# A change to a kernel

A Trainium2 kernel in raw Bass. Each change is traced through the code before it is run; then its result is given, and at the end why.

## The inputs

From the reference program:

~~~python
D_MODEL = 2048
BATCH = 1
SEQ = 256
DEPTH = 1
CONV_WIDTH = D_MODEL // 2
CONV_K = 3
HEAD_DIM = 128
ATTN_WIDTH = D_MODEL // 2
N_HEADS = ATTN_WIDTH // HEAD_DIM
D_FF = 4 * D_MODEL
BLOCK_Q = 128
EPS = 1e-6
SPLIT_SIZES = (CONV_WIDTH, CONV_WIDTH, CONV_WIDTH,
               ATTN_WIDTH, ATTN_WIDTH, ATTN_WIDTH,
               N_HEADS, D_MODEL, D_MODEL)
IN_COLS = sum(SPLIT_SIZES)
SPLIT_POINTS = tuple(int(v) for v in np.cumsum(SPLIT_SIZES)[:-1])
ATTN_WIDTH_2 = D_MODEL // 2
ATTN_HEAD_DIM = 128
N_ATTN_HEADS = ATTN_WIDTH_2 // ATTN_HEAD_DIM
SSM_WIDTH = D_MODEL - ATTN_WIDTH_2
SSM_HEAD_DIM = 64
N_SSM_HEADS = SSM_WIDTH // SSM_HEAD_DIM
N_SSM_GROUPS = 2
SSM_HEADS_PER_GROUP = N_SSM_HEADS // N_SSM_GROUPS
D_STATE = 128
SSM_CONV = 4
SSM_CHUNK = 256
SSM_CONV_CH = SSM_WIDTH + 2 * N_SSM_GROUPS * D_STATE
MOBA_BLOCK = 256
MOBA_TOPK = 3
MOBA_Q_CHUNK = 32
REL_BUCKETS = 32
REL_MAX_DIST = 128
FFN_DIM = 5632
FFN_CONV = 3
_drawn_inputs = setup_inputs
def setup_inputs(seed=0):
    out = dict(first_inputs(seed))
    for name, value in second_inputs(seed + 1).items():
        if name != "x":
            out[name + "_2"] = value
    return out
def setup_inputs(seed=0):
    import zlib
    import numpy as np
    out = dict(_drawn_inputs(seed))
    spreads = {}
    factors = {'g_mix': 2.786,
     'b_gate': 8.0,
     'g_mlp': 3.231,
     'g_final': 2.797,
     'b_ada_2': 3.964,
     'norm_mix_g_2': 3.108,
     'rel_bias_2': 3.818,
     'attn_norm_g_2': 5.19,
     'conv_ssm_b_2': 32.357,
     'd_skip_2': 196.433,
     'ssm_norm_g_2': 5.956,
     'norm_ffn_g_2': 3.938,
     'conv_ffn_b_2': 21.662}
    for name, (base, spread) in spreads.items():
        noise = np.random.default_rng([zlib.crc32(name.encode()), seed]).standard_normal(out[name].shape)
        drawn = base * np.exp(spread * noise) if base else spread * noise
        out[name] = __import__('jax').numpy.asarray(drawn.astype(out[name].dtype))
    for name, factor in factors.items():
        out[name] = (out[name] * factor).astype(out[name].dtype)
    return out
~~~

## The kernel

This version passes the check below. Parts that the changes do not touch are left out, as marked.

~~~python
from collections import namedtuple
from contextlib import ExitStack
import numpy as np
import concourse.bass as bass
from concourse import mybir
from concourse.alu_op_type import AluOpType as ALU
F32 = mybir.dt.float32
F32R = mybir.dt.float32r
ACT = mybir.ActivationFunctionType
AX_X = mybir.AxisListType.X
P = 128
T = 256
# ... lines 13 to 18 left out
SSM_HEADS = 16
# ... lines 20 to 42 left out
IDENT_AT, LEOL_AT, SPARE_AT, MASK_AT, FLIP_AT, CONST_N = 0, 128, 512, 768, 1152, 1280
GROUP1 = 2 * FF_BLOCKS
GROUP2 = 2 * FFN_BLOCKS + NC
STREAM = [("gate", 16), ("conv_in", 16), ("conv_mul", 8), ("v", 8), ("qk", 16), ("gate2", 16), ("branch", 16), ("mix", 16),
          ("ff", FF_GROUPS * GROUP1), ("in2", 20), ("heads", 3 * N_HEADS), ("out2", 16),
          ("ffn", FFN_GROUPS * GROUP2)]
PAIR0, _n = {}, 0
for _name, _size in STREAM:
    PAIR0[_name] = _n
    _n += _size // 2
ADA0 = {"gate": 0, "conv_in": 10, "v": 26, "qk": 32, "mix": 48, "ff": 64}
NORMS = ["n1", "n2", "n3", "n3b", "ng0", "ng1", "na", "n4", "n5"]
NTH = {_name: _i + 1 for _i, _name in enumerate(NORMS)}
CHUNKS = {"h%d" % (_i + 1): NC * _i for _i in range(4)}
HEAD_SLOTS = 3 * N_HEADS
TAPS = {"conv_mul": 0, "in2_conv": 24, "up": 24 + 3 * CONV_CH}
# ... lines 59 to 65 stand in the diff
        ctx.enter_context(nc.sbuf_tensor("arena", [P, NC * 2 * T + Z_BLOCKS * T + 8], F32))
        placed = {}
        def sb(name, shape, dt=F32):
            placed[name] = (nc.sbuf_base + 31) // 32 * 32
            return ctx.enter_context(nc.sbuf_tensor(name, shape, dt))
        def rounded(name, shape, over, at):
            return nc.alloc_sbuf_tensor_at(name, shape, F32R, offset=placed[over] + 4 * at)
        sems = {}
        def sem(name):
            if name not in sems:
                sems[name] = ctx.enter_context(nc.semaphore(name.replace(".", "_")))
            return sems[name]
        U = nc.alloc_sbuf_tensor_at("U", [P, NC, 2 * T], F32R, offset=base)
        G = nc.alloc_sbuf_tensor_at("G", [P, NC, 2, T], F32, offset=base)
        Z = nc.alloc_sbuf_tensor_at("Z", [P, Z_BLOCKS, T], F32, offset=base + NC * 2 * T * 4)
# ... lines 81 to 87 left out
        c_rows = [Z[:, 40:44, :].rearrange("p a t -> p (a t)"), Z[:, 32:36, :].rearrange("p a t -> p (a t)")]
        vec = sb("vec", [P, VEC_N])
        con = sb("con", [P, CONST_N])
        ones = sb("ones", [P, P])
# ... lines 92 to 94 left out
        scratch = sb("scratch", [P, 3072])
        small = sb("small", [P, 496])
# ... lines 97 to 104 left out
        wf_raw = scratch[:, 2816:2944].rearrange("p (k n) -> p k n", k=NC)
        wdt_raw = scratch[:, 2560:2816].rearrange("p (k n) -> p k n", k=NC)
        rel = sb("rel", [REL_BUCKETS + 1, 8])
        relhot = Z[0:REL_BUCKETS + 1, 36:38, :].rearrange("p a t -> p (a t)")[:, 0:REL_W]
        relrow = Z[0:8, 38:40, :].rearrange("p a t -> p (a t)")[:, 0:REL_W]
        bank = [ctx.enter_context(nc.psum_tensor(f"bank{i}", [P, 512], F32)) for i in range(8)]
        std = bank[4][:, T:2 * T]
        ident = con[:, IDENT_AT:IDENT_AT + P]
        LEOL = con[:, LEOL_AT:LEOL_AT + 384]
        LEO, LE = LEOL[:, 0:256], LEOL[:, 0:128]
        GT = con[:, SPARE_AT + P:SPARE_AT + 2 * P]
# ... lines 116 to 118 left out
        def V(name, i=0, n=1):
            return vec[:, bass.ds(VEC_AT[name] + i, n)]
        def work(i):
            return scratch[:, i * T:(i + 1) * T]
        half = [work(0), work(1)]
        total = [work(2), work(3)]
        gate_total = [work(2), work(6)]
        wide = [work(4), work(5)]
        narrow_rows = scratch[0:32, 1024:1536]
        conv = [work(6), work(7)]
        half2 = [work(8), work(9)]
        sig = [work(10), work(11)]
        c_sigs = [scratch[:, 1024:2048], scratch[:, 2048:3072]]
        adaf = ada_w[:, :, :].rearrange("p a b -> p (a b)")
# ... lines 133 to 150 stand in the diff
        ssg = work(9)
        R_group, ss_group = [R2, work(9)], [work(2), work(3)]
        bank_of_sum = {"n3b": 7, "ng0": 3, "ng1": 5}
        def flat(ap):
            return ap.rearrange("p a t -> p (a t)")
        def zb(i, n=1):
            return flat(Z[:, bass.ds(i, n), :])
        def xb(i, n=1):
            return flat(X[:, bass.ds(i, n), :])
        def ob(buf, i, part):
            return flat(buf[:, bass.ds(i, 1), part * T:(part + 1) * T])
        block = ctx.enter_context(nc.Block())
        def piece(sp, pair, s, tiles, tile_pair, first=False):
            if not first:
                sp.wait_ge(sem("w_split"), 4 * pair + s + 1)
            cols = tiles.shape[2]
            lo, up = (0, PIECE) if s % 2 == 0 else (PIECE, cols)
            if cols < 2 * PIECE:
                cut = (cols // P + 1) // 2 * P
                lo, up = (0, cut) if s % 2 == 0 else (cut, cols)
            src = tiles[bass.ds(2 * tile_pair + s // 2, 1), :, lo:up].rearrange("a p c -> (a p) c")
# ... lines 172 to 176 left out
        def cast_high0(act, A, slot):
            act.wait_ge(sem("w_landed%d" % slot), 16)
            A(w_hi[:, slot, :], w_raw[:, slot, :], ACT.Copy).then_inc(sem("w_high"), 1)
        def load_c_row(engine, n):
            engine.dma_start(c_rows[n], bass.AP(t["c_row"].tensor, n * ADA_K, [[0, P], [1, ADA_K]]))\
                .then_inc(sem("c_landed"), 16)
        def ssm_y(dve, STT, j):
            dve.wait_ge(sem("ssm.out"), 2 * j + 2)
            STT(zb(2 * j), zb(2 * j), V("d_skip", j), bank[5][:, 0:256], ALU.mult, ALU.add)\
                .then_inc(sem("ssm.y"), 1)
        @block.sync
        def _(sp):
# ... lines 189 to 216 left out
            for n, (m, size) in enumerate(OUT_PARTS):
                sp.wait_ge(sem("final.out"), n + 1)
                sp.dma_start(t["out"][:, m:m + size, :], Z[:, m:m + size, :]).then_inc(sem("out_stored"), 16)
            sp.wait_ge(sem("out_stored"), 16 * len(OUT_PARTS))
        @block.tensor
        def _(pe):
            def mm(out, lhsT, rhs, start, stop):
                return nc.tensor.matmul(out, lhsT, rhs, start=start, stop=stop, skip_group_check=True)
# ... lines 225 to 273 left out
            def sum_squares(name, source=None):
# ... lines 275 to 282 left out
                mm(out[:, 0:T], ones[:, :], squares, True, True).then_inc(sem("norm.summed"), 1)
# ... lines 284 to 287 left out
            for b in range(2):
                last = mm(bank[6][:, b:b + 1], ss[:, b * P:(b + 1) * P], ones[:, 0:1], b == 0, True)
# ... lines 290 to 292 left out
            def narrow(w, rows, nth):
                pe.wait_ge(sem("wn_split"), nth)
                for k in range(NC):
                    last = mm(bank[5][0:rows, :], w[:, k, :], H[:, k, :], k == 0, k == NC - 1)
                last.then_inc(sem("soft.rows"), 1)
            def turn_narrow(heads, nth):
                pe.wait_ge(sem("soft.copied"), nth)
                pe.wait_ge(sem("sel_ready"), 2)
                sel = small[0:2 * heads, SEL_AT[heads]:SEL_AT[heads] + heads]
# ... lines 302 to 312 left out
            mm(bank[5][0:40, 0:128], log_cols[:, 0, :], LE, True, False)
            mm(bank[5][0:40, 128:384], log_cols[:, 0, :], LEO, False, False)
            mm(bank[5][0:40, 256:384], log_cols[:, 1, :], LE, False, True).then_inc(sem("f.summed"), 1)
# ... lines 316 to 319 left out
            def attention(name, tl, k_step, k0, v0, fill, out_sem, out0, ahead):
                def scores(h):
# ... lines 322 to 325 left out
                    q, k = tl.qs[h % 2], zb(k0 + k_step * h)
# ... lines 327 to 337 left out
                def turn_probs(h):
# ... lines 339 to 341 left out
                    for b in range(3):
                        last = nc.tensor.transpose(bank[6][:, b * P:(b + 1) * P], tl.prob[h % 2][:, b * P:(b + 1) * P], ident)
                    last.then_inc(sem(name + ".p_turned"), 1)
                def mix(h):
# ... lines 346 to 349 left out
                    mm(bank[7][:, 0:256], tl.vtok[h % 2][:, 0:128], tl.probT[h % 2][:, 0:256], True, False)
                    mm(bank[7][:, 128:256], tl.vtok[h % 2][:, 128:256], tl.probT[h % 2][:, 256:384], False, True)\
# ... lines 352 to 363 left out
            pe.wait_ge(sem("f.rows"), 1)
# ... lines 365 to 387 left out
            pe.wait_ge(sem("rel_ones"), 1)
            mm(bank[6][0:8, 0:REL_W], rel[:, :], relhot, True, True).then_inc(sem("rel_made"), 1)
            keep_warm(9)
            sum_squares("n3")
            sum_squares("n3b", "ff")
            keep_warm(14)
            def turn_channels(n):
                b, q = n // 2, n % 2
                if n == 0:
                    pe.wait_ge(sem("in2_conv.out"), 8)
                    pe.wait_ge(sem("ssm.steps"), 2)
                if n >= 2:
                    pe.wait_ge(sem("xdt_ready"), n - 1)
                for j in range(4):
# ... lines 402 to 407 stand in the diff
            narrow(wdt, 32, 2)
            pair_of_units(PAIR0["in2"] + 6, H, NC)
            turn_narrow(16, 2)
            pair_of_units(PAIR0["in2"] + 7, H, NC)
# ... lines 412 to 417 stand in the diff
            def scores(h):
                pe.wait_ge(sem("at2.q"), h + 1)
                pe.wait_ge(sem("at2.k"), h + 1)
                if h:
                    pe.wait_ge(sem("at2.exps"), 2 * h)
                q, k = at2.qs[h % 2], zb(36 + h % 2)
                mm(bank[2][:, 0:128], q[:, 0:128], k[:, 0:128], True, False)
                mm(bank[2][:, 128:384], q[:, 128:256], k, False, False)
                pe.wait_ge(sem("relb_landed%d" % (h % 2)), 16 * (h // 2 + 1))
                mm(bank[2][:, 0:128], flip, relb[h % 2][:, 128:256], False, False)
                mm(bank[2][:, 128:384], flip, relb[h % 2], False, True).then_inc(sem("at2.scores"), 1)
            def turn(h):
                pe.wait_ge(sem("at2.v"), h + 1)
                if h:
# ... lines 432 to 443 left out
                for b in range(3):
                    last = nc.tensor.transpose(bank[6][:, b * P:(b + 1) * P], at2.prob[h % 2][:, b * P:(b + 1) * P], ident)
                last.then_inc(sem("at2.p_turned"), 1)
            def mix(h):
                pe.wait_ge(sem("at2.v_copied"), h + 1)
                pe.wait_ge(sem("at2.p_copied"), h + 1)
                if h:
                    pe.wait_ge(sem("at2.out"), 2 * h)
                mm(bank[7][:, 0:256], at2.vtok[h % 2][:, 0:128], at2.probT[h % 2][:, 0:256], True, False)
                mm(bank[7][:, 128:256], at2.vtok[h % 2][:, 128:256], at2.probT[h % 2][:, 256:384], False, True)\
                    .then_inc(sem("at2.mixed"), 1)
            def state_products():
                pe.wait_ge(sem("in2_conv.out"), CONV_CH)
                pe.wait_ge(sem("rel_made"), 1)
                for grp in range(2):
# ... lines 459 to 471 stand in the diff
                if h == 0:
                    pe.wait_ge(sem("xdt_ready"), 4)
                elif h % 2 == 0:
                    pe.wait_ge(sem("ssm.y"), j)
                o = bank[5][rows:rows + 64, 0:256]
                o2 = bank[5][rows:rows + 64, 128:256]
                w = ssm_w[h % 2]
                mm(o, xd[:, h * 64:(h + 1) * 64], w[:, 0:256], True, False)
                mm(o2, xd[:, 1024 + h * 64:1024 + (h + 1) * 64], w[:, 256:384], False, True).then_inc(sem("ssm.out"), 1)
            def head_slot(i):
                h, what = i // 3, i % 3
                between = None
                if what == 2:
                    between = lambda: scores(h)
                elif what == 0 and i:
                    between = lambda: turn(h - 1)
                unit(PAIR0["heads"] + i // 2, i % 2, H, NC, between=between)
                if what == 0 and i:
                    mix(h - 1)
                if i == 0:
# ... lines 492 to 499 stand in the diff
            for i in range(HEAD_SLOTS):
                head_slot(i)
            def half_unit(pair, slot, half, first=0, end=FIRST_CHUNKS):
                if first == 0:
                    pe.wait_ge(sem("w_split"), CREDIT + 4 * pair + slot + 1)
                for c in range(first, end):
                    k = 8 * half + c
                    if slot == 0:
                        pe.wait_ge(sem("out2.operand"), k + 1)
                    lhs = slice(c * P, (c + 1) * P)
                    start, stop = k == 0, k == NC - 1
                    if c % 2 == 0:
                        mm(bank[slot][:, :], w_hi[:, slot, lhs], B[:, k, :], start, False)
                        last = mm(bank[slot][:, T:2 * T], w_lo[:, slot, lhs], B[:, k, 0:T], False, stop)
# ... lines 514 to 579 left out
        def _(act):
            A = nc.scalar.activation
            def cast_high(pair, par, h):
# ... lines 583 to 585 left out
                A(w_hi[:, slot, :], w_raw[:, slot, :], ACT.Copy).then_inc(sem("w_high"), 1)
            def load_sqrt():
                A(small[:, 16:17], epsb[:, 0:1], ACT.Sqrt)
            def load_sigmoid():
                A(small[:, 16:17], V("g_mix"), ACT.Sigmoid)
            def load_ada(chunk, slot):
                act.wait_ge(sem("ada_acc"), chunk)
                act.dma_start(ada_w[:, slot, :], t["w_ada"][bass.ds(chunk, 1)].rearrange("a p c -> (a p) c"))\
                    .then_inc(sem("ada_landed%d" % slot), 16)
            def take_half(pair, par, scale=1.0, slot=None):
# ... lines 596 to 598 left out
                A(half[par], src[:, T:2 * T], ACT.Copy, scale=scale).then_inc(sem("halves"), 1)
# ... lines 600 to 609 left out
            def first_chunks(i):
                act.wait_ge(sem("x_landed%d" % i), 16)
                for k in range(4 * i, 4 * i + 4):
                    A(H[:, k, 0:T], X[:, k, :], ACT.Copy, scale=V("g_mix", k)).then_inc(sem("h_high"), 1)
# ... lines 614 to 641 left out
            A(small[:, 0:2], bank[6][:, 0:2], ACT.Sqrt, bias=epsb[:, 0:1], scale=1.0 / D).then_inc(sem("n1.stdtok"), 1)
# ... lines 643 to 648 left out
            A(wf[:, :, 0:8], wf_raw, ACT.Copy).then_inc(sem("wn_high"), 1)
# ... lines 650 to 654 left out
            def copy_narrow(rows, nth):
                act.wait_ge(sem("soft.rows"), nth)
                A(narrow_rows[0:rows, :], bank[5][0:rows, :], ACT.Copy).then_inc(sem("soft.copied"), 1)
            copy_narrow(16, 1)
            act.wait_ge(sem("wdt_landed"), 16)
            A(wdt[:, :, 0:16], wdt_raw, ACT.Copy).then_inc(sem("wn_high"), 1)
            for i in range(2):
                for par in range(2):
                    plain(PAIR0["conv_in"] + i, par, ADA0["conv_in"] + 2 * i + par)
                    if 2 * i + par == 2:
                        act.wait_ge(sem("soft.nabs"), 1)
                        A(small[:, 64:80], small[:, 80:96], ACT.Exp).then_inc(sem("soft.exp"), 1)
                        act.wait_ge(sem("soft.exp"), 1)
                        A(small[:, 96:112], small[:, 64:80], ACT.Ln, bias=1.0).then_inc(sem("soft.ln"), 1)
            act.wait_ge(sem("con_landed"), 32)
            act.wait_ge(sem("sel_ready"), 4)
            A(ident_r[:, :], ident, ACT.Copy).then_inc(sem("con_rounded"), 1)
            A(MASK_r[:, :], MASK, ACT.Copy).then_inc(sem("con_rounded"), 1)
# ... lines 673 to 676 left out
            A(decay_rows[:, :], bank[5][0:40, 0:384], ACT.Copy).then_inc(sem("f.rows_high"), 1)
            with act.Fori(0, 4) as i:
                for par in range(2):
# ... lines 680 to 682 left out
                    A(ob(B, 2 * i + par, 0), wide[par], ACT.Copy).then_inc(sem("conv_mul.high"), 1)
# ... lines 684 to 691 left out
            def attention(name, tl, q0, q_step, fill, ahead):
                def scale_q(h):
                    if h >= 2:
                        act.wait_ge(sem(name + ".scores"), h - 1)
                    A(tl.qs[h % 2], zb(q0 + q_step * h), ACT.Copy, scale=HEAD_SCALE).then_inc(sem(name + ".q_scaled"), 1)
                def copy_values(h):
# ... lines 698 to 700 left out
                    A(tl.vtok[h % 2], bank[4 + h % 2][:, 0:256], ACT.Copy).then_inc(sem(name + ".v_copied"), 1)
                def exps(h):
# ... lines 703 to 705 left out
                    for b, (lo, up) in enumerate(((0, 128), (128, 384))):
                        c = 128 + 2 * h + b
                        A(tl.prob[h % 2][:, lo:up], bank[2 + h % 2][:, lo:up], ACT.Exp, bias=small[:, c:c + 1],
                          accum_out=small[:, c + 16:c + 17]).then_inc(sem(name + ".exps"), 1)
                def copy_probs(h):
# ... lines 711 to 713 left out
                    A(tl.probT[h % 2], bank[6][:, 0:384], ACT.Copy).then_inc(sem(name + ".p_copied"), 1)
                def high(h):
                    act.wait_ge(sem(name + ".mixed"), h + 1)
                    A(ob(B, 8 + h, 0), bank[7][:, 0:256], ACT.Copy).then_inc(sem(name + ".high"), 1)
# ... lines 718 to 748 left out
            with act.Fori(0, 8) as i:
                for par in range(2):
                    pair, m = PAIR0["branch"] + i, 2 * i + par
                    act.wait_ge(sem("branch.gated"), 2 * m + 2)
                    A(sig[par], flat(G[:, bass.ds(m, 1), 0, :]), ACT.Sigmoid, bias=V("b_gate", m)).then_inc(sem("gates_open"), 1)
                    A(wide[par], flat(G[:, bass.ds(m, 1), 1, :]), ACT.Sigmoid, bias=V("b_gate", 16 + m)).then_inc(sem("gates_open"), 1)
                    act.wait_ge(sem("piece_used"), CREDIT + 4 * pair + 2 * par + 2)
                    A(half[par], bank[par][:, T:2 * T], ACT.Copy).then_inc(sem("halves_b"), 1)
                    A(half2[par], bank[2 + par][:, T:2 * T], ACT.Copy).then_inc(sem("halves_b"), 1)
# ... lines 758 to 761 left out
                    A(ob(U, m, 0), conv[par], ACT.Copy).then_inc(sem("merged_high"), 1)
            c_sigmoid(1)
            with act.Fori(0, 8) as i:
                for par in range(2):
# ... lines 766 to 770 left out
                    A(ob(H, m, 0), xb(m), ACT.Copy, scale=V("g_mlp", m)).then_inc(sem("h_high"), 1)
# ... lines 772 to 820 left out
                if between:
                    between()
                conv_sigmoid(i, 0)
                plain(PAIR0["in2"] + i, 1, cast_ahead=cast_ahead)
                act.wait_ge(sem("in2.z_raw"), i + 1)
                A(sig[1], zb(2 * i + 1), ACT.Sigmoid).then_inc(sem("z_sig"), 1)
            def soft_steps():
                A(small[:, 480:496], V("a_log", 0, 16), ACT.Exp).then_inc(sem("a_exp"), 1)
                act.wait_ge(sem("soft.nabs"), 2)
                A(small[:, 224:256], small[:, 256:288], ACT.Exp).then_inc(sem("soft.exp"), 1)
                act.wait_ge(sem("soft.exp"), 2)
                A(small[:, 288:320], small[:, 224:256], ACT.Ln, bias=1.0).then_inc(sem("soft.ln"), 1)
            channels_and_gate(0, cast_ahead=True)
            with act.Fori(1, 6) as i:
                channels_and_gate(i)
# ... lines 836 to 844 stand in the diff
                    act.wait_ge(sem("at2.p_turned"), h - 1)
                for b, (lo, up) in enumerate(((0, 128), (128, 384))):
                    c = 128 + 2 * h + b
                    A(at2.prob[h % 2][:, lo:up], bank[2][:, lo:up], ACT.Exp, bias=small[:, c:c + 1],
                      accum_out=small[:, c + 16:c + 17]).then_inc(sem("at2.exps"), 1)
            def copy_values(h):
                act.wait_ge(sem("at2.v_turned"), h + 1)
                if h >= 2:
                    act.wait_ge(sem("at2.mixed"), h - 1)
                A(at2.vtok[h % 2], bank[4][:, 0:256], ACT.Copy).then_inc(sem("at2.v_copied"), 1)
            def copy_probs(h):
                act.wait_ge(sem("at2.p_turned"), h + 1)
                A(at2.probT[h % 2], bank[6][:, 0:384], ACT.Copy).then_inc(sem("at2.p_copied"), 1)
            def take_out(h):
                act.wait_ge(sem("at2.mixed"), h + 1)
                if h >= 2:
                    act.wait_ge(sem("na.ss"), h - 1)
# ... lines 862 to 871 stand in the diff
                    act.wait_ge(sem("norm.squares"), NTH["ng0"])
                A(Z[:, 40:44, :], Z[:, 8 * grp:8 * grp + 8:2, :], ACT.Square).then_inc(sem("ssm.squared"), 1)
            def ssm_high(k):
                act.wait_ge(sem("ssm.normed"), k + 1)
                A(ob(B, k, 0), work(4 + k % 4), ACT.Copy).then_inc(sem("out2.high"), 1)
            def head_slot(i):
                h, what = i // 3, i % 3
                if what == 2:
                    exps(h)
                elif what == 0 and i:
                    copy_values(h - 1)
                    copy_probs(h - 1)
                plain(PAIR0["heads"] + i // 2, i % 2, scale=HEAD_SCALE if what == 0 else 1.0)
                if i < SSM_HEADS:
# ... lines 886 to 898 left out
            def attn_high(h):
                act.wait_ge(sem("attn.normed"), h + 1)
                A(ob(B, 8 + h, 0), attn_out[:, h, :], ACT.Copy).then_inc(sem("out2.high"), 1)
# ... lines 902 to 914 left out
            def gated_unit(name, pair, par, m, block, gate, squares, ahead=True, last=False, first=False, slot=None):
                if last or first:
                    cast_high(pair + 1, par, 0)
                take_half(pair, par, mod[:, bass.ds(gate + block, 1)], slot)
# ... lines 919 to 925 left out
                if squares:
                    act.wait_ge(sem(name + ".x"), m + 1)
                    A(wide[par], xb(block), ACT.Square).then_inc(sem(name + ".squared"), 1)
                    if name == "down":
                        A(zb(block), xb(block), ACT.Copy, scale=V("g_out", block)).then_inc(sem("down.gained"), 1)
# ... lines 931 to 943 left out
            def ffn_group(g, final):
                pair = PAIR0["ffn"] + 19 * g
                load_sigmoid()
                def up(i, cast_ahead=False):
# ... lines 948 to 959 left out
                    A(ob(U, i, 0), wide[0], ACT.Copy).then_inc(sem("u_high"), 1)
# ... lines 961 to 979 left out
        def _(dve):
            v = nc.vector
            TT, STT, TS = v.tensor_tensor, v.scalar_tensor_tensor, v.tensor_scalar
# ... lines 983 to 987 left out
            def split_low(pair, par, h):
                slot = 2 * par + h
                dve.wait_ge(sem("w_high"), 4 * pair + slot + 1)
                TT(w_lo[:, slot, :], w_raw[:, slot, :], w_hi[:, slot, :].bitcast(F32), ALU.subtract)\
                    .then_inc(sem("w_split"), 1)
            def add_halves(pair, par, out):
                dve.wait_ge(sem("halves"), units_with_half(pair, par))
                TT(out, bank[par][:, 0:T], half[par], ALU.add).then_inc(sem("bank_read"), 1)
# ... lines 996 to 1000 left out
            def add_ada(chunk, row, par):
                dve.wait_ge(sem("ada_landed%d" % par), turn_value(chunk, par))
                STT(ada_w[:, par, :], ada_w[:, par, :], 1.0, c_rows[row], ALU.mult, ALU.mult,
                    accum_out=ada_sum[:, bass.ds(chunk, 1)]).then_inc(sem("ada_acc"), 1)
# ... lines 1005 to 1016 left out
            v.memset(ones[:, :], 1.0).then_inc(sem("ones_ready"), 1)
# ... lines 1018 to 1023 left out
            def first_low(i):
                dve.wait_ge(sem("w_high"), i + 1)
                TT(w_lo[:, i, :], w_raw[:, i, :], w_hi[:, i, :].bitcast(F32), ALU.subtract).then_inc(sem("w_split"), 1)
            for i in range(4):
                for k in range(4 * i, 4 * i + 4):
                    dve.wait_ge(sem("h_high"), k + 1)
                    STT(H[:, k, T:2 * T], X[:, k, :], V("g_mix", k), H[:, k, 0:T].bitcast(F32), ALU.mult, ALU.subtract)\
# ... lines 1031 to 1047 left out
            def add_squares(n, size, other):
                dve.wait_ge(sem("x_squares"), n)
                link(TT(zb(0, size), zb(0, size), zb(other, size), ALU.add))
# ... lines 1051 to 1057 left out
            TT(ss[:, :], zb(0), zb(1), ALU.add).then_inc(sem("norm.squares"), 1)
# ... lines 1059 to 1070 left out
            link(v.reciprocal(small[:, 2:4], small[:, 0:2]))
            dve.wait_ge(sem("wn_high"), 1)
            TT(wf[:, :, 8:16], wf_raw, wf[:, :, 0:8].bitcast(F32), ALU.subtract).then_inc(sem("wn_split"), 1)
            silu_row(0)
            with dve.Fori(0, 5) as i:
                for par in range(2):
                    plain_normed("gate", PAIR0["gate"] + 3 + i, par, flat(G[:, bass.ds(i + 3, 1), par, :]),
                                 ADA0["gate"] + 2 * i + par)
            y, nabs, l = small[:, 48:64], small[:, 80:96], small[:, 96:112]
            logf = small[:, 112:128]
# ... lines 1081 to 1085 left out
            for heads in (8, 16):
                at = SEL_AT[heads]
                TT(small[0:2 * heads, at:at + heads], ident[0:2 * heads, 0:heads], ident[0:2 * heads, heads:2 * heads], ALU.add)\
# ... lines 1089 to 1092 left out
            TT(wdt[:, :, 16:32], wdt_raw, wdt[:, :, 0:16].bitcast(F32), ALU.subtract).then_inc(sem("wn_split"), 1)
# ... lines 1094 to 1096 left out
            for b in range(2):
                s = slice(8 * b, 8 * b + 8)
                link(STT(y[:, s], bank[4][:, s], small[:, 2 + b:3 + b], V("b_f", 0, 8), ALU.mult, ALU.add))
# ... lines 1100 to 1103 left out
            link(STT(logf, y, 0.0, l, ALU.min, ALU.subtract))
# ... lines 1105 to 1111 left out
            TT(decay_rows[32:40, :], bank[5][32:40, 0:384], decay_rows[32:40, :].bitcast(F32), ALU.subtract)\
                .then_inc(sem("f.rows"), 1)
            with dve.Fori(0, 4) as i:
                for par in range(2):
# ... lines 1116 to 1124 left out
                    STT(conv[par][:, 1:T], u[:, 0:T - 1], V("conv_w", 8 + m), conv[par][:, 1:T], ALU.mult, ALU.add)\
                        .then_inc(sem("tap"), 1)
                    dve.wait_ge(sem("tap"), 3 * m + 2)
                    STT(conv[par][:, 2:T], u[:, 0:T - 2], V("conv_w", m), conv[par][:, 2:T], ALU.mult, ALU.add)\
# ... lines 1129 to 1133 left out
                    TT(ob(B, m, 1), wide[par], ob(B, m, 0).bitcast(F32), ALU.subtract).then_inc(sem("branch.operand"), 1)
# ... lines 1135 to 1144 left out
            def attention(name, tl, fill, out_sem):
                def maxes(h):
                    dve.wait_ge(sem(name + ".scores"), h + 1)
                    for b, (lo, up) in enumerate(((0, 128), (128, 384))):
                        c = 128 + 2 * h + b
                        v.tensor_reduce(small[:, c:c + 1], bank[2 + h % 2][:, lo:up], AX_X, ALU.max, negate=True)\
                            .then_inc(sem(name + ".maxes"), 1)
                def normalise(h):
                    dve.wait_ge(sem(name + ".exps"), 2 * h + 2)
                    c = 144 + 2 * h
                    link(v.reciprocal(small[:, c + 16:c + 18], small[:, c:c + 2]))
                    for b, (lo, up) in enumerate(((0, 128), (128, 384))):
                        TS(tl.prob[h % 2][:, lo:up], tl.prob[h % 2][:, lo:up], small[:, c + 16 + b:c + 17 + b], None, ALU.mult)\
                            .then_inc(sem(name + ".probs"), 1)
                def finish(h):
                    dve.wait_ge(sem(name + ".high"), h + 1)
                    TT(ob(B, 8 + h, 1), bank[7][:, 0:256], ob(B, 8 + h, 0).bitcast(F32), ALU.subtract)\
# ... lines 1162 to 1177 left out
            with dve.Fori(0, 8) as i:
                for par in range(2):
                    pair, m = PAIR0["branch"] + i, 2 * i + par
                    dve.wait_ge(sem("halves_b"), 2 * m + 2)
                    TT(total[par], bank[par][:, 0:T], half[par], ALU.add).then_inc(sem("branch.sum"), 1)
                    TT(conv[par], bank[2 + par][:, 0:T], half2[par], ALU.add).then_inc(sem("bank_read"), 1)
# ... lines 1184 to 1190 left out
                    TT(conv[par], total[par], conv[par], ALU.add).then_inc(sem("merge"), 1)
                    split_low(pair + 1, par, 1)
                    dve.wait_ge(sem("merged_high"), m + 1)
                    TT(ob(U, m, 1), conv[par], ob(U, m, 0).bitcast(F32), ALU.subtract).then_inc(sem("merged"), 1)
# ... lines 1195 to 1199 left out
            def add_square(name, par, local):
                dve.wait_ge(sem(name + ".squared"), local + 1)
                dve.wait_ge(sem(name + ".ss"), local + 1)
                TT(ss[:, :], ss[:, :], wide[par], ALU.add).then_inc(sem(name + ".ss"), 1)
# ... lines 1204 to 1208 left out
            with dve.Fori(0, 8) as i:
                for par in range(2):
# ... lines 1211 to 1214 left out
                    TT(xb(m), xb(m), total[par], ALU.add).then_inc(sem("mix.x"), 1)
# ... lines 1216 to 1219 left out
                    STT(ob(H, m, 1), xb(m), V("g_mlp", m), ob(H, m, 0).bitcast(F32), ALU.mult, ALU.subtract)\
# ... lines 1221 to 1224 left out
            def ff_group(g, final):
                pair = PAIR0["ff"] + 16 * g
                with dve.Fori(0, 8) as i:
                    for par in range(2):
# ... lines 1229 to 1236 left out
                        TT(ob(U, u, 1), conv[par], ob(U, u, 0).bitcast(F32), ALU.subtract).then_inc(sem("ff.u_ready"), 1)
# ... lines 1238 to 1240 left out
                def second(i, par, last=False):
# ... lines 1242 to 1250 left out
                    TT(xb(u), xb(u), total[par], ALU.add).then_inc(sem("ff.x"), 1)
# ... lines 1252 to 1255 left out
                    if final:
# ... lines 1257 to 1259 left out
                        TT(ssg, ssg, conv[par], ALU.add).then_inc(sem("ff.ssg"), 1)
# ... lines 1261 to 1263 left out
                if final:
# ... lines 1265 to 1268 left out
                    STT(ssg, ss[:, :], EPS, ssg, ALU.mult, ALU.add).then_inc(sem("norm.squares"), 1)
# ... lines 1270 to 1272 left out
            link(TT(mod[:, :], ada_sum[:, 0:ADA_BLOCKS], ada_sum[:, ADA_BLOCKS:2 * ADA_BLOCKS], ALU.add))
            link(TT(mod[:, :], mod[:, :], V("b_ada", 0, ADA_BLOCKS), ALU.add))
            link(STT(g1[:, :], mod[:, 16:32], 1.0, V("g_mix2", 0, 16), ALU.add, ALU.mult))
# ... lines 1276 to 1279 left out
            def modulated(gain, shift, chunks, normed):
                for k in range(NC):
                    STT(zb(16 + k), xb(k), gain[:, k:k + 1], R[:, :], ALU.mult, ALU.mult).then_inc(sem("normed"), 1)
                for k in range(NC):
                    dve.wait_ge(sem("h_high"), chunks + k + 1)
                    dve.wait_ge(sem("normed"), normed + k + 1)
                    STT(H[:, k, T:2 * T], zb(16 + k), mod[:, shift + k:shift + k + 1], H[:, k, 0:T].bitcast(F32),
                        ALU.add, ALU.subtract).then_inc(sem("h_ready"), 1)
# ... lines 1288 to 1291 left out
            link(STT(g2[:, :], mod[:, 64:80], 1.0, V("g_ffn", 0, 16), ALU.add, ALU.mult))
            def evacuate(pair, par, out, split_ahead=False, scale=None):
# ... lines 1294 to 1296 left out
                if scale is None:
                    last = TT(out, bank[par][:, 0:T], half[par], ALU.add)
                else:
                    last = STT(out, bank[par][:, 0:T], scale, half[par], ALU.mult, ALU.add)
# ... lines 1301 to 1304 left out
            def conv_unit(pair, par, m, out, split_ahead=False):
# ... lines 1306 to 1308 left out
                TS(conv[par], u, V("ssm_w", 36 + m), V("ssm_b", m), ALU.mult, ALU.add).then_inc(sem("tap"), 1)
                for d in range(1, 4):
                    dve.wait_ge(sem("tap"), TAPS["in2_conv"] + 3 * m + d)
                    step = STT(conv[par][:, d:T], u[:, 0:T - d], V("ssm_w", 36 - 12 * d + m), conv[par][:, d:T],
                               ALU.mult, ALU.add)
                    step.then_inc(sem("tap" if d < 3 else "in2_conv.conv"), 1)
# ... lines 1315 to 1338 left out
            y, nabs, l = small[:, 320:352], small[:, 256:288], small[:, 288:320]
            dt, dta = small[:, 352:384], small[:, 384:416]
            channels_and_gate(6)
            dve.wait_ge(sem("soft.logits"), 2)
            for b in range(2):
                s = slice(16 * b, 16 * b + 16)
                link(TT(y[:, s], bank[4][:, s], V("dt_bias", 0, 16), ALU.add))
            STT(nabs, y, -1.0, y, ALU.mult, ALU.min).then_inc(sem("soft.nabs"), 1)
            channels_and_gate(7)
            dve.wait_ge(sem("soft.ln"), 2)
            link(STT(dt, y, 0.0, l, ALU.max, ALU.add))
            dve.wait_ge(sem("a_exp"), 1)
            for b in range(2):
                s = slice(16 * b, 16 * b + 16)
                STT(dta[:, s], dt[:, s], -1.0, small[:, 480:496], ALU.mult, ALU.mult).then_inc(sem("ssm.steps"), 1)
            for m in range(8, CONV_CH):
                conv_unit(PAIR0["in2"] + m // 2 + 4, m % 2, m, zb(24 + m))
# ... lines 1356 to 1361 stand in the diff
                for b, (lo, up) in enumerate(((0, 128), (128, 384))):
                    c = 128 + 2 * h + b
                    v.tensor_reduce(small[:, c:c + 1], bank[2][:, lo:up], AX_X, ALU.max, negate=True)\
                        .then_inc(sem("at2.maxes"), 1)
            def normalise(h):
                dve.wait_ge(sem("at2.exps"), 2 * h + 2)
                c = 144 + 2 * h
                link(v.reciprocal(small[:, c + 16:c + 18], small[:, c:c + 2]))
                for b, (lo, up) in enumerate(((0, 128), (128, 384))):
                    TS(at2.prob[h % 2][:, lo:up], at2.prob[h % 2][:, lo:up], small[:, c + 16 + b:c + 17 + b], None, ALU.mult)\
                        .then_inc(sem("at2.probs"), 1)
            def add_attn(h):
                dve.wait_ge(sem("at2.out"), 2 * h + 1)
                if h:
                    dve.wait_ge(sem("na.ss"), h)
                    TT(ss[:, :], ss[:, :], sig[h % 2], ALU.add).then_inc(sem("na.ss"), 1)
                else:
                    v.tensor_copy(ss[:, :], sig[0]).then_inc(sem("na.ss"), 1)
            def ssm_weights(h):
                dve.wait_ge(sem("ssm.exp"), h + 1)
                if h >= 2:
                    dve.wait_ge(sem("ssm.out"), h - 1)
                TT(ssm_w[h % 2], ssm_e[h % 2], cbm[h // 8], ALU.mult).then_inc(sem("ssm.weights"), 1)
            def ssm_gate(j):
                ssm_y(dve, STT, j)
                dve.wait_ge(sem("ssm.y"), j + 1)
                TT(zb(2 * j), zb(2 * j), zb(2 * j + 1), ALU.mult).then_inc(sem("ssm.gated"), 1)
            def group_squares(grp):
                dve.wait_ge(sem("ssm.squared"), grp + 1)
                v.tensor_reduce(ss_group[grp], Z[:, 40:44, :].rearrange("p c t -> p t c"), AX_X, ALU.add)\
                    .then_inc(sem("norm.squares"), 1)
            def ssm_normed(k):
                if k >= 4:
                    dve.wait_ge(sem("out2.operand"), k - 3)
                STT(work(4 + k % 4), zb(2 * k), V("g_ssm", k), R_group[k // 4], ALU.mult, ALU.mult)\
                    .then_inc(sem("ssm.normed"), 1)
            def ssm_low(k):
                dve.wait_ge(sem("out2.high"), k + 1)
                TT(ob(B, k, 1), work(4 + k % 4), ob(B, k, 0).bitcast(F32), ALU.subtract).then_inc(sem("out2.operand"), 1)
            def head_slot(i):
# ... lines 1402 to 1414 left out
                out = (at2.qs[h % 2], zb(36 + h % 2), zb(38 + h % 2))[what]
# ... lines 1416 to 1424 left out
                if i < SSM_HEADS:
# ... lines 1426 to 1440 left out
            def attn_low(h, n):
                dve.wait_ge(sem("out2.high"), 8 + h + n)
                TT(B[:, 8 + h:8 + h + n, T:2 * T], attn_out[:, h:h + n, :], B[:, 8 + h:8 + h + n, 0:T].bitcast(F32), ALU.subtract)\
# ... lines 1444 to 1460 left out
            def gated(name, pair, par, m, block, gate, squares, ahead=True, last=False, first=False, slot=None):
# ... lines 1462 to 1466 left out
                STT(total[par], src[:, 0:T], mod[:, bass.ds(gate + block, 1)], half[par], ALU.mult, ALU.add)\
# ... lines 1468 to 1474 left out
                TT(xb(block), xb(block), total[par], ALU.add).then_inc(sem(name + ".x"), 1)
# ... lines 1476 to 1496 left out
            def ffn_conv(pair, par, m, n):
                dve.wait_ge(sem("bank_read"), n)
                u = total[par]
                TS(conv[par], u, V("ffn_w", 176 + m), V("ffn_b", m), ALU.mult, ALU.add).then_inc(sem("tap"), 1)
                dve.wait_ge(sem("tap"), TAPS["up"] + 2 * m + 1)
                STT(conv[par][:, 1:T], u[:, 0:T - 1], V("ffn_w", 88 + m), conv[par][:, 1:T], ALU.mult, ALU.add)\
                    .then_inc(sem("tap"), 1)
                dve.wait_ge(sem("tap"), TAPS["up"] + 2 * m + 2)
                STT(conv[par][:, 2:T], u[:, 0:T - 2], V("ffn_w", m), conv[par][:, 2:T], ALU.mult, ALU.add)\
                    .then_inc(sem("up.conv"), 1)
            def ffn_group(g, final):
                pair = PAIR0["ffn"] + 19 * g
                def up(i, split_ahead=False):
# ... lines 1510 to 1527 left out
                    TT(ob(U, i, 1), wide[0], ob(U, i, 0).bitcast(F32), ALU.subtract).then_inc(sem("ffn.u_ready"), 1)
# ... lines 1529 to 1544 left out
                ffn_group(g, False)
            ffn_group(FFN_GROUPS - 1, True)
            signal_squares("n5", "down")
            inverse("n5")
            dve.wait_ge(sem("down.gained"), NC)
            for m, size in OUT_PARTS:
                TT(Z[:, m:m + size, :], Z[:, m:m + size, :], R[:, :].unsqueeze(1).to_broadcast([P, size, T]), ALU.mult)\
                    .then_inc(sem("final.out"), 1)
        @block.gpsimd
        def _(pool):
            pool.wait_ge(sem("relrow_ready"), 1)
            pool.dma_start(t["rel_rows"], relrow[:, :]).then_inc(sem("relrow_stored"), 16)
            pool.wait_ge(sem("relrow_stored"), 16)
            def bias_rows(h):
                if h >= 2:
# ... lines 1560 to 1580 stand in the diff
    t_ = np.arange(P)
    ident = np.eye(P)
    le = (t_[:, None] <= t_[None, :]) * 1.0
    gt = (t_[:, None] > t_[None, :]) * 1.0
    one = np.ones((P, P))
    causal = np.where(t_[None, :] <= t_[:, None], 0.0, FAR)
    con = np.concatenate([ident, le, one, le, one, gt, causal, 0 * one, causal, ident[:, ::-1]], 1)
    return np.ascontiguousarray(con.astype(np.float32))
def make_onehot():
    dist = 255 - np.arange(REL_W)
    n = np.maximum(dist, 0)
    exact = REL_BUCKETS // 2
    nf = np.maximum(n, exact).astype(np.float32)
    large = exact + (np.log(nf / np.float32(exact)) / np.float32(np.log(REL_MAX_DIST / exact))
                     * np.float32(REL_BUCKETS - exact)).astype(np.int32)
# ... lines 1596 to 1608 left out
def layout(a):
# ... lines 1610 to 1617 left out
    row = lambda v: np.broadcast_to(v, (P, v.shape[-1]))
    conv2 = a["conv_ffn_w_2"][0]
    out2 = tiles(np.concatenate([a["w_out_2"][0][1024:], a["w_out_2"][0][:1024]]))
    vectors = {
        "g_mix": columns(a["g_mix"]), "g_mlp": columns(a["g_mlp"]), "b_gate": columns(a["b_gate"]),
        "conv_w": np.concatenate([columns(a["conv_w"][0, j]) for j in range(3)], 1),
        "b_f": row(a["b_f"]), "g_final": columns(a["g_final"]),
        "b_ada": columns(a["b_ada_2"]), "g_mix2": columns(a["norm_mix_g_2"]), "g_attn": columns(a["attn_norm_g_2"]),
        "ssm_w": np.concatenate([columns(a["conv_ssm_w_2"][0, j]) for j in range(4)], 1),
        "ssm_b": columns(a["conv_ssm_b_2"]), "dt_bias": row(a["dt_bias_2"]), "a_log": row(a["a_log_2"]),
# ... lines 1628 to 1652 left out
        "w_out2": np.concatenate([out2[0:4, :, 0:1024].reshape(2, 2, P, 1024).transpose(0, 2, 1, 3).reshape(2, P, D),
                                  out2[0:4, :, 1024:].reshape(2, 2, P, 1024).transpose(0, 2, 1, 3).reshape(2, P, D), out2[4:]]),
        "w_up": up,
        "w_down": np.concatenate([tiles(g) for g in down]),
    }
    return {name: np.ascontiguousarray(array) for name, array in arrays.items()}
def kernel(**a):
    import concourse.bacc as bacc
    from concourse.bass_utils import run_bass_kernel_spmd
    arrays = layout(a)
    nc = bacc.Bacc("TRN2", target_bir_lowering=False, num_devices=1)
    t, given = {}, {}
    for name, array in arrays.items():
        given["in_" + name] = array
# ... lines 1667 to 1672 stand in the diff
    return np.ascontiguousarray(out.transpose(2, 1, 0)).reshape(1, T, D)
~~~

## The check

Each version is built for the chip and then run in the instruction-level simulator with its race detector on. The run must end, and the outputs must be finite and agree with the reference within bounds. A version can fail by a data race, a semaphore race, a deadlock, NaN or inf, wrong values, a read of memory that it has not written, or a refusal by the build. The simulator fills memory that was never written with NaN and refuses most reads of bytes that still belong to an earlier tile.

## Change 1, to the kernel above

~~~diff
--- before.py
+++ after.py
@@ -59,7 +59,7 @@
 OUT_PARTS = [(0, 4), (4, 4), (8, 4), (12, 2), (14, 2)]
 Z_BLOCKS = 44
 CREDIT = 4
-Tiles = namedtuple("Tiles", "qs vtok prob probT dec0 dec1")
+Tiles = namedtuple("Tiles", "qs vtok prob probT dec")
 def build(nc, t):
     with ExitStack() as ctx:
         base = (nc.sbuf_base + 31) // 32 * 32
@@ -133,18 +133,20 @@
         def pair_at(area, col, size):
             return [area[:, col:col + size], area[:, col + size:col + 2 * size]]
         at1 = Tiles(qs=pair_at(scratch, 1792, T), vtok=pair_at(adaf, 1280, T), prob=pair_at(adaf, 0, 384),
-                    probT=pair_at(scratch, 768, 384), dec0=None, dec1=None)
+                    probT=pair_at(scratch, 768, 384), dec=None)
         log_cols = scratch[:, 2944:3024].rearrange("p (b n) -> p b n", b=2)
         decay_rows = rounded("decay_rows", [40, 384], "scratch", 2560)
         decay_pick = rounded("decay_pick", [40, 8], "small", 440)
         idle = G[:, :, :, :].rearrange("p a b t -> p (a b t)")
         at2 = Tiles(qs=pair_at(idle, 0, T), vtok=pair_at(idle, 512, T), prob=pair_at(idle, 1024, 384),
-                    probT=pair_at(idle, 1792, 384), dec0=pair_at(idle, 2560, 256), dec1=pair_at(idle, 3072, 128))
+                    probT=pair_at(idle, 1792, 384), dec=pair_at(idle, 2560, 384))
         relb = pair_at(idle, 3328, T)
         ssm_w = pair_at(idle, 3840, 384)
         cbm = pair_at(idle, 4608, 384)
         xd = idle[:, 5376:7424]
         ssm_e = pair_at(idle, 7424, 384)
+        dec_rows = Z[0:SSM_HEADS, 40:42, :].rearrange("p a t -> p (a t)")[:, 0:384]
+        dec_cols = small[:, 64:112].rearrange("p (n h) -> p n h", n=3)
         attn_out = adaf.rearrange("p (h t) -> p h t", h=N_HEADS)
         R2 = work(8)
         R_squared = work(9)
@@ -402,6 +404,13 @@
                     last = nc.tensor.transpose(bank[4 + n % 2][:, j * P:(j + 1) * P],
                                                zb(2 * (4 * q + j))[:, b * P:(b + 1) * P], ident)
                 last.then_inc(sem("xs_turned"), 1)
+            def step_sums():
+                step = [small[:, 384 + 16 * b:400 + 16 * b] for b in range(2)]
+                for b in range(2):
+                    mm(bank[3][0:SSM_HEADS, b * P:(b + 1) * P], step[b], LE, True, True)
+                mm(bank[3][:, 256:272], LE, step[0], True, True)
+                mm(bank[3][:, 272:288], GT, step[0], True, True)
+                mm(bank[3][:, 288:304], LE, step[1], True, True).then_inc(sem("ssm.sums"), 1)
             pair_high_first(PAIR0["in2"], CHUNKS["h3"])
             with pe.Fori(1, 6) as i:
                 pair_of_units(PAIR0["in2"] + i, H, NC)
@@ -412,6 +421,7 @@
             pair_of_units(PAIR0["in2"] + 8, H, NC)
             turn_channels(0)
             turn_channels(1)
+            step_sums()
             pair_of_units(PAIR0["in2"] + 9, H, NC)
             turn_channels(2)
             turn_channels(3)
@@ -459,13 +469,6 @@
                     b_, c_ = zb(32 + grp), zb(34 + grp)
                     mm(bank[6 + grp][:, 0:256], b_[:, 0:128], c_, True, False)
                     mm(bank[6 + grp][:, 256:384], b_[:, 128:256], c_[:, 128:256], False, True).then_inc(sem("cb_ready"), 1)
-            def decays(h):
-                pe.wait_ge(sem("ssm.decay_ready"), 2 * h + 2)
-                if h:
-                    pe.wait_ge(sem("ssm.exp"), h)
-                mm(bank[3][:, 0:256], GT, at2.dec0[h % 2], True, False)
-                mm(bank[3][:, 128:256], ones[:, :], at2.dec1[h % 2], False, False)
-                mm(bank[3][:, 256:384], GT, at2.dec1[h % 2], False, True).then_inc(sem("ssm.decays"), 1)
             def outputs(h):
                 j, rows = h // 2, 64 * (h % 2)
                 pe.wait_ge(sem("ssm.weights"), h + 1)
@@ -492,8 +495,6 @@
                     state_products()
                 if 1 <= i <= SSM_HEADS:
                     outputs(i - 1)
-                if i < SSM_HEADS:
-                    decays(i)
                 if i == 18:
                     sum_squares("ng0")
                     sum_squares("ng1")
@@ -836,9 +837,15 @@
             copy_narrow(32, 2)
             channels_and_gate(6)
             channels_and_gate(7, between=soft_steps)
+            def copy_rows():
+                act.wait_ge(sem("ssm.sums"), 1)
+                A(dec_rows[:, 0:256], bank[3][0:SSM_HEADS, 0:256], ACT.Copy).then_inc(sem("ssm.rows"), 1)
+                A(dec_rows[:, 256:384], bank[3][0:SSM_HEADS, 128:256], ACT.Copy).then_inc(sem("ssm.rows"), 1)
             for m in range(8, CONV_CH):
                 plain(PAIR0["in2"] + m // 2 + 4, m % 2)
                 conv_sigmoid(m, m % 2)
+                if m == 9:
+                    copy_rows()
             def exps(h):
                 act.wait_ge(sem("at2.maxes"), 2 * h + 2)
                 if h >= 2:
@@ -862,10 +869,10 @@
                 A(sig[h % 2], bank[7][:, 0:256], ACT.Square).then_inc(sem("at2.out"), 1)
                 A(attn_out[:, h, :], bank[7][:, 0:256], ACT.Copy, scale=V("g_attn", h)).then_inc(sem("at2.out"), 1)
             def ssm_exp(h):
-                act.wait_ge(sem("ssm.decays"), h + 1)
+                act.wait_ge(sem("ssm.decay_ready"), h + 1)
                 if h >= 2:
                     act.wait_ge(sem("ssm.weights"), h - 1)
-                A(ssm_e[h % 2], bank[3][:, 0:384], ACT.Exp).then_inc(sem("ssm.exp"), 1)
+                A(ssm_e[h % 2], at2.dec[h % 2], ACT.Exp).then_inc(sem("ssm.exp"), 1)
             def ssm_squares(grp):
                 act.wait_ge(sem("ssm.gated"), 4 * grp + 4)
                 if grp:
@@ -1356,6 +1363,9 @@
                 if m % 2:
                     for n in (m - 9, m - 8):
                         turned_channels(n)
+                if m == 9:
+                    dve.wait_ge(sem("ssm.sums"), 1)
+                    v.tensor_copy(dec_cols, bank[3][:, 256:304].rearrange("p (n h) -> p n h", n=3)).then_inc(sem("ssm.cols"), 1)
             dve.wait_ge(sem("relrow_stored"), 16)
             def maxes(h):
                 dve.wait_ge(sem("at2.scores"), h + 1)
@@ -1560,21 +1570,33 @@
                     pool.wait_ge(sem("at2.scores"), h - 1)
                 rows = bass.AP(t["rel_rows"].tensor, h * REL_W, [[1, P], [1, 256]])
                 pool.dma_start(relb[h % 2], rows).then_inc(sem("relb_landed%d" % (h % 2)), 16)
-            def decay_operands(h):
+            def decay_row(h):
                 if h >= 2:
-                    pool.wait_ge(sem("ssm.decays"), h - 1)
-                for out, ones_below, b in ((at2.dec0, LEO, 0), (at2.dec1, LE, 1)):
-                    step = small[:, 384 + 16 * b + h:385 + 16 * b + h]
-                    nc.gpsimd.tensor_scalar(out[h % 2], ones_below, step, None, ALU.mult)\
-                        .then_inc(sem("ssm.decay_ready"), 1)
+                    pool.wait_ge(sem("ssm.exp"), h - 1)
+                row = bass.AP(t["dec_rows"].tensor, h * 384, [[0, P], [1, 384]])
+                pool.dma_start(at2.dec[h % 2], row).then_inc(sem("ssm.row_landed%d" % (h % 2)), 16)
+            def decay_exponents(h):
+                pool.wait_ge(sem("ssm.row_landed%d" % (h % 2)), 16 * (h // 2 + 1))
+                before, behind, later = (dec_cols[:, n, h:h + 1] for n in range(3))
+                tile = at2.dec[h % 2]
+                nc.gpsimd.tensor_scalar(tile[:, 0:128], tile[:, 0:128], before, 0.0, ALU.subtract, ALU.min)
+                nc.gpsimd.tensor_scalar(tile[:, 128:256], tile[:, 128:256], behind, 0.0, ALU.add, ALU.min)
+                nc.gpsimd.tensor_scalar(tile[:, 256:384], tile[:, 256:384], later, 0.0, ALU.subtract, ALU.min)\
+                    .then_inc(sem("ssm.decay_ready"), 1)
             bias_rows(0)
             bias_rows(1)
-            pool.wait_ge(sem("ssm.steps"), 2)
-            decay_operands(0)
-            decay_operands(1)
+            pool.wait_ge(sem("ssm.rows"), 2)
+            pool.dma_start(t["dec_rows"], dec_rows).then_inc(sem("dec_rows_stored"), 16)
+            pool.wait_ge(sem("dec_rows_stored"), 16)
+            decay_row(0)
+            decay_row(1)
+            pool.wait_ge(sem("ssm.cols"), 1)
+            decay_exponents(0)
             for i in range(HEAD_SLOTS):
+                if i + 1 < SSM_HEADS:
+                    decay_exponents(i + 1)
                 if i + 2 < SSM_HEADS:
-                    decay_operands(i + 2)
+                    decay_row(i + 2)
                 if i % 3 == 2 and i // 3 + 2 < N_HEADS:
                     bias_rows(i // 3 + 2)
 def make_constants():
@@ -1667,6 +1689,7 @@
         t[name] = nc.dram_tensor("in_" + name, array.shape, F32, kind="ExternalInput").ap()
     t["out"] = nc.dram_tensor("out_xT", (P, NC, T), F32, kind="ExternalOutput").ap()
     t["rel_rows"] = nc.dram_tensor("rel_rows", (N_HEADS, REL_W), F32, kind="Internal").ap()
+    t["dec_rows"] = nc.dram_tensor("dec_rows", (SSM_HEADS, 384), F32, kind="Internal").ap()
     build(nc, t)
     r = run_bass_kernel_spmd(nc, [given], core_ids=[0])
     out = r.results[0]["out_xT"]
~~~

### Trace

1. The hunks in order.
   - `Tiles` swaps `dec0 dec1` for `dec`. at1 gets `dec=None`, and at2 gets `pair_at(idle, 2560, 384)`.
   - New views: `dec_rows` = Z partitions 0:16, blocks 40:42, 384 columns. `dec_cols` = small[:, 64:112] as (3, 16).
   - PE: `step_sums` puts five matmuls into bank 3 and increments `ssm.sums`, called after `turn_channels(1)`. `decays` and its call are removed.
   - ACT: `copy_rows` after m == 9, two increments of `ssm.rows`. `ssm_exp` waits on `ssm.decay_ready` and reads SBUF.
   - DVE: copies bank 3 columns 256:304 to `dec_cols` at m == 9, incrementing `ssm.cols`.
   - Pool: stores the rows to DRAM, broadcasts them back per head, and does three `tensor_scalar` per head.
   - Host: a new internal DRAM tensor (16, 384).

2. Is the arithmetic the same? `con` is ident, le, one, le, one, gt, ..., so LE is columns 128:256 and GT is 640:768, with GT[k,m] = (k > m). The old exponents were the sums of step over m < k <= n within block 0, the tail of block 0 after m plus block 1 up to n, and m < k <= n within block 1.
   The new rows are prefix sums r0, r1, r1. The columns are `LE.T step0`, `GT.T step0` and `LE.T step1`. The results are r0 - before, r1 + behind and r1 - later. For n >= m these equal the old sums. For n < m the old value was 0; the steps are non-positive (`dt, -1.0, small[:, 480:496]`), so the difference is non-negative and `ALU.min` with 0.0 gives 0. Same values, up to fp32 rounding of prefix differences.

3. Shapes and flags in bank 3. `step[b]` is [128,16] and LE is [128,128], so the output [16,128] fits `bank[3][0:SSM_HEADS, ...]`. The others are [128,16] at 256, 272 and 288. Every matmul has start True. Does a later start spoil an earlier result? The Trainium skill's PSUM page says only bits are cleared, not data, and nothing accumulates here afterwards, so all 304 columns stay readable.

4. Are the operands of `step_sums` ready? `turn_channels(0)` waits `ssm.steps` at 2 on the same PE queue, and small[:, 384:416] is `dta`. The old path to bank 3 rested on the same event, through Pool's removed wait. Printed earlier users of bank 3 are the branch units and the first attention. Their readers precede `ssm.steps` in the ACT and DVE programs. Lines of the unit helpers are left out, but `add_halves` shows `bank[par]`, banks 0 and 1.

5. Deadlock at m == 9? PE order: pair 8, turns 0 and 1, `step_sums`, pair 9. Units 8 and 9 belong to pair 8, so ACT reaches `copy_rows` without needing pair 9. DVE does `turned_channels` 0 and 1, then waits. Turn 1 has no `xdt_ready` wait, since n >= 2 is required. All three engines proceed.

6. Reads of bank 3. ACT: `act.wait_ge(sem("ssm.sums"), 1)`, then partitions 0:16, columns 0:256 and 128:256. DVE: the same wait, then all partitions, columns 256:304. Does anything order these two reads? No: ACT increments `ssm.rows`, which only Pool waits on, and DVE increments `ssm.cols`, likewise. Both touch bank 3, quadrant 0. The Trainium skill's PSUM page says two engines at one bank and quadrant collide, reads against reads included. Whether the instants overlap depends on how long DVE stays in `turned_channels(1)`, whose body is left out. No bytes are changed by either side, so as a memory race this pair is read against read. It is a hardware hazard that stays open.

7. Store and reload. Pool waits `ssm.rows` at 2, stores `dec_rows`, waits `dec_rows_stored` at 16, then issues rows 0 and 1. Each DRAM read therefore follows a full completion. The pattern [[0,P],[1,384]] at h*384 ends at 15*384+384 = 6144 = 16*384, in bounds.

8. Who else holds these bytes? Z blocks 40:44 were `c_rows[0]`, whose printed reader is `add_ada`, and the sums it makes are reduced into `mod` before this layer. The later `ssm_squares` write waits `ssm.gated`, which descends from the loaded rows. small 64:112 held the first layer's exp, nabs and l, last read at `logf`. at2's statistics start at 128. The `dec` pair ends at 2560+768 = 3328, exactly where `relb` begins.

9. Pool loop by hand.
   - Prologue: rows 0 and 1 issued, `ssm.cols` waited, exponents(0) waits `row_landed0` at 16, `decay_ready` becomes 1.
   - i = 0: exponents(1) waits `row_landed1` at 16; row 2 waits `ssm.exp` 1. ACT's exp(0) needs `decay_ready` 1, already there.
   - i = 7: exponents(8) waits `row_landed0` at 16*5 = 80, with rows 0, 2, 4, 6 and 8 issued; row 9 waits `ssm.exp` 8.
   - i = 14: exponents(15) waits `row_landed1` at 128, with eight odd rows issued. No row 16.

   Two loads on one semaphore never overlap: row h follows exp(h-2), which follows the landing of row h-2. The count cannot be met early.

10. Could `bias_rows` stall the chain? At i = 2 it waits `at2.scores` 1, from PE slot 2. Exponents through 3 are out by then, and PE needs only weights 0 to get through slot 1. At i = 5 it needs scores 2, from slot 5, with exponents through 6 out. No cycle appears.

11. The tile's three slices carry one increment, on the third instruction. Can ACT read the first two too early? The skill gives GpSimd as strict FIFO, and per core each share follows the previous one. The third instruction completes only when all eight cores have finished it. Slices are disjoint, and each core reads its own partitions, so the stale cross-core case does not arise. The overwrite by row h waits `ssm.exp` at h-1.

12. Operand legality: Pool reads only SBUF, with a [P,1] fp32 scalar and an immediate. ACT and DVE read PSUM and write SBUF. The DMAs touch SBUF and DRAM. `ssm_e` keeps its `ssm.weights` wait.

13. Bank 3 reuse by `sum_squares("ng0")`: it awaits squares that descend from both `ssm.rows` and `ssm.cols` through Pool, exp and weights. Removing PE's `ssm.exp` wait loses nothing.

14. Weighing: values, handoffs, counts and bounds close. The riskiest new access is the broadcast load over `at2.dec`, closed by `pool.wait_ge(sem("ssm.exp"), h - 1)`. The open point is the unordered ACT and DVE read of bank 3, which would fail as B if read pairs are counted or overlap; it cannot alter data by itself. The forecast is a narrow pass, with B the main rival.

Verdict before the run: it passes the check (chance of passing: 57 in 100).

### Result

The version failed with a data race.

~~~text
PsumBankConflict: PSUM bank conflict (core 0): DVE READ(bank3) and the earlier Activation READ(bank3) both use PSUM bank 3, partitions 0-31, and nothing orders them: the earlier instruction is Activation instruction #1360 and engine DVE is only synchronized with Activation instructions through #1358.
Prior Instruction I-7307 : ACT Activation out=[dt.float32@Z_51_set+10496:[[11264, 16], [1, 128]]] in=[dt.float32@bank3_set+128:[[512, 16], [1, 128]], 0, 1, 0] func=ActivationFunctionType.Copy  update:S[ssm_rows]++1
Current Instruction I-10681 : DVE TensorCopy wait:S[ssm_sums]>=1 out=[dt.float32@small_set+64:[[496, 128], [1, 48]]] in=[dt.float32@bank3_set+256:[[512, 128], [1, 48]]]  update:S[ssm_cols]++1
~~~

## Trying a fix

Step 6 found it: the message pairs ACT's second `copy_rows` read, Activation #1360, with DVE's `dec_cols` copy on bank 3, partitions 0-31; DVE knows ACT only through #1358. A repair must order DVE after both ACT copies, which `ssm.rows` at 2 supplies.

~~~diff
--- before.py
+++ after.py
@@ -1365,5 +1365,5 @@
                         turned_channels(n)
                 if m == 9:
-                    dve.wait_ge(sem("ssm.sums"), 1)
+                    dve.wait_ge(sem("ssm.rows"), 2)
                     v.tensor_copy(dec_cols, bank[3][:, 256:304].rearrange("p (n h) -> p n h", n=3)).then_inc(sem("ssm.cols"), 1)
             dve.wait_ge(sem("relrow_stored"), 16)
~~~

`ssm.rows` reaches 2 only after both ACT reads, and those follow `ssm.sums`, so the DVE copy is ordered after PE as well. ACT reaches `copy_rows` without needing `ssm.cols`, so no cycle shows in the printed lines. What remains is what the first stop hid: Pool's first two `tensor_scalar` writes carry no increment of their own, and the exponents are now prefix differences with more rounding. These risks weigh less than the closed fault. Chance of passing: 75 in 100.

The patched version passed the check.

The run confirms that the added order closes the conflict and that no second fault stops the check; the patched version was not run on a chip. The patch cures the fault. "A repair must order DVE after both ACT copies" is too strong: ACT waiting for `ssm.cols` before its copies would order the pair as well.

## Why change 1 failed

The deciding rule, from the Trainium skill's PSUM page, is that two engines on one bank and quadrant conflict, reads against reads and disjoint columns included. The checker needs missing order, not a measured overlap. Before the change, in the printed lines, only ACT's `ssm_exp` read bank 3 in this phase, and PE's waits on `ssm.exp` kept its matmuls apart from that read.

A chip would be harmed whenever the reads overlap: that page measures `PSUM_COLLISION`, status 1004 and mostly wrong data in colliding reads. This kernel on a chip: not run.

The trace in hindsight. Step 6 reached the exact pair and rightly answered "Does anything order these two reads? No". It left the pair open as a hardware hazard, but discounted it as a memory race with "No bytes are changed by either side". Step 14 then let the outcome depend on whether read pairs "are counted or overlap".

Step 14 went further with "it cannot alter data by itself". That is false by the page step 6 cited: colliding readers mostly get wrong data.

Two printed facts should have settled the forecast. The check runs with the race detector on and fails a version by a data race, and the rule that step 6 cited counts reads against reads. A pair with no order was therefore a failure to expect whatever its timing.

The patched version passed, so the handoffs and counts that steps 9 and 10 recount did not stop it.

To carry over. When a change lets two engines access one PSUM bank, look for the wait or chain of waits that orders the two accesses. If they share a bank and a 32-partition quadrant and nothing orders them, count it as a conflict even with disjoint columns and no write.
